# A change to a kernel

A Trainium2 kernel in Tile. Each change is traced through the code before it is run; then its result is given, and at the end why.

## The inputs

From the reference program:

~~~python
D_MODEL = 2048
BATCH = 1
SEQ = 256
DEPTH = 2
GRID_W = 64
N_MEM = 256
EPS = 1e-6
SSM_GROUP = 16
SSM_STATE = 64
SSM_GROUPS = 48
SSM_WIDTH = SSM_GROUPS * SSM_GROUP
DN_HEADS = 6
DN_HEAD_DIM = 128
DN_WIDTH = DN_HEADS * DN_HEAD_DIM
DN_CONV = 5
DN_CHUNK = 64
ATT_HEADS = 8
ATT_KV_HEADS = 2
ATT_HEAD_DIM = 128
ATT_WIDTH = ATT_HEADS * ATT_HEAD_DIM
ATT_KV_WIDTH = ATT_KV_HEADS * ATT_HEAD_DIM
ATT_BLOCK = 128
ROPE_THETA = 10000.0
MEM_HEADS = 4
MEM_HEAD_DIM = 128
MEM_WIDTH = MEM_HEADS * MEM_HEAD_DIM
N_BRANCH = 4
BRANCH_WIDTHS = (SSM_WIDTH, DN_WIDTH, ATT_WIDTH, MEM_WIDTH)
BRANCH_OFFSETS = (0, SSM_WIDTH, SSM_WIDTH + DN_WIDTH, SSM_WIDTH + DN_WIDTH + ATT_WIDTH)
BRANCH_TOTAL = SSM_WIDTH + DN_WIDTH + ATT_WIDTH + MEM_WIDTH
IN_SPLITS = (
    SSM_WIDTH, SSM_WIDTH,
    DN_WIDTH, DN_WIDTH, DN_WIDTH, 2 * DN_HEADS, 2 * DN_HEADS, DN_WIDTH,
    ATT_WIDTH, ATT_KV_WIDTH, ATT_KV_WIDTH, ATT_WIDTH,
    MEM_WIDTH, MEM_WIDTH,
    N_BRANCH * D_MODEL,
)
~~~

The reference program's inputs, by name, type and shape:

~~~text
x: float32 [1, 256, 2048]
mem: float32 [1, 256, 2048]
norm_g: float32 [2, 2048]
w_in: float32 [2, 2048, 16408]
ssm_a_re: float32 [2, 2, 48, 64]
ssm_a_im: float32 [2, 2, 48, 64]
ssm_log_step: float32 [2, 2, 48]
ssm_b_re: float32 [2, 2, 48, 64, 16]
ssm_b_im: float32 [2, 2, 48, 64, 16]
ssm_c_re: float32 [2, 2, 48, 16, 64]
ssm_c_im: float32 [2, 2, 48, 16, 64]
ssm_d: float32 [2, 768]
ssm_w_glu: float32 [2, 768, 768]
ssm_b_glu: float32 [2, 768]
dn_conv: float32 [2, 2304, 5]
dn_a_log: float32 [2, 2, 6]
dn_dt_bias: float32 [2, 2, 6]
dn_norm_g: float32 [2, 128]
attn_q_norm: float32 [2, 128]
attn_k_norm: float32 [2, 128]
mem_norm_g: float32 [2, 2048]
w_mem_kv: float32 [2, 2048, 1024]
w_branch: float32 [2, 3072, 2048]
w_out: float32 [2, 2048, 2048]
final_norm_g: float32 [2048]
~~~

## The kernel

This version passes the check below. Parts that the changes do not touch are left out, as marked.

~~~python
import math
from contextlib import ExitStack
import numpy as np
import concourse.bass as bass
import concourse.tile as tile
from concourse import mybir
F32 = mybir.dt.float32
F32R = mybir.dt.float32r
AF = mybir.ActivationFunctionType
ALU = mybir.AluOpType
AX = mybir.AxisListType
AP = bass.AP
PSUM = bass.MemoryType.PSUM
DRAM = bass.MemoryType.DRAM
D_MODEL = 2048
SEQ = 256
DEPTH = 2
GRID_W = 64
EPS = 1e-6
G_SSM, N_SSM, P_SSM = 48, 64, 16
SSM_W = 768
DN_H = 6
DN_W = 768
ATT_H, KV_H = 8, 2
MEM_H = 4
HD = 128
KT = D_MODEL // 128
NT = SEQ // 128
CW = 1024
NSCR = 13
# ... lines 31 to 35 left out
NSMALL = _o
# ... lines 37 to 40 left out
NCONST = _o
_SPLITS = (("u", 768), ("za", 768), ("dq", 768), ("dk", 768), ("dv", 768), ("da", 12), ("db", 12),
           ("zb", 768), ("aq", 1024), ("ak", 256), ("av", 256), ("zc", 1024), ("mq", 512),
           ("zm", 512), ("gate", 4 * D_MODEL))
OFF = {}
# ... lines 46 to 49 left out
IN_W = _o
BR_OFF = {"A": 0, "B": 768, "C": 1536, "M": 2560}
BR_W = {"A": 768, "B": 768, "C": 1024, "M": 512}
BR_IX = {"A": 0, "B": 1, "C": 2, "M": 3}
class Unit:
    def __init__(self, kind, name, src, nk, layer, idx=0, br=None):
        self.kind, self.name, self.src, self.nk = kind, name, src, nk
        self.layer, self.idx, self.br = layer, idx, br
        self.kpc = {"T": 4, "N": 2, "D": 8}[kind]
        self.cols = {"T": 256, "N": 512, "D": 128}[kind]
        self.nch = -(-nk // self.kpc)
ORDER = ("u gB0 dab mem gB1 mq aq d0 akv gA0 gB2 gB3 zm d1 gpM0 gpM1 gpM2 gpM3 d2 zc gpC0 gpC1 gpC2 gpC3 zb gA1 pB0 pB1 pB3 pB2 glu gA2 za gA3 pA0 pA1 pA2 pA3 out",
         "mem dab d0 u mq aq akv gB2 gB0 gB1 d1 gB3 zm gpM1 gpM0 gpM2 gpM3 d2 zc gpC0 gpC3 gpC1 gA0 gpC2 zb gA2 pB0 gA1 pB3 pB1 glu pB2 za gA3 pA0 pA1 pA2 pA3 out")
def layer_units(layer):
    U = []
    def add(kind, name, src, n=1, **kw):
        w = {"T": 256, "N": 512, "D": 128}[kind]
        for i in range(n // w):
            U.append(Unit(kind, name, (src[0], src[1] + i * w), KT, layer, i, **kw))
    def block(what, br, nb):
        if what == "g":
            U.append(Unit("N", "gate", ("w_in", OFF["gate"] + BR_IX[br] * D_MODEL + nb * 512), KT, layer, nb, br=br))
        else:
            U.append(Unit("N", "prod", ("w_branch", nb * 512, BR_OFF[br]), BR_W[br] // 128, layer, nb, br=br))
# ... lines 74 to 105 left out
def dqkv_tile(j):
    h, t = divmod(j, 3)
    return OFF[("dq", "dk", "dv")[t]] + h * HD
# ... lines 109 to 133 left out
        def put(name, v, p0=0):
            o, n = SMALL[name]
            out[l, p0:p0 + v.shape[0], o:o + n] = v
# ... lines 137 to 149 left out
def pack_s5(inp):
    def f(l):
        dn = lambda v: v[l].transpose(0, 2, 1).reshape(128, G_SSM)
        st = np.broadcast_to(inp["ssm_log_step"][l][:, None, :], (2, N_SSM, G_SSM)).reshape(128, G_SSM)
        d = np.zeros((4, 2, P_SSM, 12, P_SSM), np.float32)
        for i in range(P_SSM):
            d[:, 0, i, :, i] = inp["ssm_d"][l].reshape(12, 4, P_SSM)[:, :, i].T
        b = [inp[n][l].transpose(0, 2, 1, 3).reshape(128, 768) for n in ("ssm_b_re", "ssm_b_im")]
        c = [inp[n][l].transpose(0, 3, 1, 2).reshape(128, 768) for n in ("ssm_c_re", "ssm_c_im")]
        return np.concatenate([dn(inp["ssm_a_re"]), dn(inp["ssm_a_im"]), st, d.reshape(128, 192)] + b + c, 1)
    return np.ascontiguousarray(np.stack([f(l) for l in range(DEPTH)]))
def shape_consts():
    out = np.zeros((128, NCONST), np.float32)
    def put(name, v):
        o, n = CONSTS[name]
        out[:, o:o + n] = v
# ... lines 166 to 178 left out
class Bank:
    def __init__(self, tiles):
        self.free = list(tiles)
    def put(self, *tiles):
        self.free += tiles
class Meter:
    def __init__(self, eng, load, names, per, fixed):
        self._e, self._load, self._names, self._per, self._fixed = eng, load, names, per, fixed
    def __getattr__(self, name):
        f = getattr(self._e, name)
        def call(*args, **kw):
            o = kw.get("in_", kw.get("out", args[0] if args else None))
            if o is not None and name != "dma_start":
                for e in self._names:
                    self._load[e] += self._fixed + self._per * o.free_size()
            return f(*args, **kw)
        return call
class Builder:
    DRAIN = {"V": 1.1, "S": 1}
    LIMIT = {"V": 2.125, "S": 2}
    FLOOR = {"V": 0.7, "S": 0.8}
    RANK = ((3, 2, 4, 5), (5, 2, 4, 3))
    PREP_RANK = (3.5, 2.5)
    LAG = 2
    AHEAD = 2
    def __init__(self, ctx, tc, a, out):
        self.tc, self.nc, self.a, self.out = tc, tc.nc, a, out
        self.ready, self.count, self.acts = set(), {}, {}
# ... lines 207 to 209 left out
        self.V = Meter(tc.nc.vector, self.load, "V", 1.04e-3, 0.06)
        self.S = Meter(tc.nc.scalar, self.load, "S", 0.84e-3, 0.19)
        self.PE = Meter(tc.nc.tensor, self.load, "VS", -0.6e-3, -0.02)
        self.G = tc.nc.gpsimd
        ep = lambda name, bufs=1, **kw: ctx.enter_context(tc.tile_pool(name=name, bufs=bufs, **kw))
# ... lines 215 to 221 left out
        self.t = t = lambda name, shape, dt=F32: self.const.tile(shape, dt, name=name)
        self.banks = Bank([self.psb.tile([128, 512], F32, name=f"bank{i}") for i in range(4)])
# ... lines 224 to 227 left out
        self.gt = t("gt", [128, 2, 512])
# ... lines 229 to 233 left out
        self.x1 = [self.dram.tile([SEQ, D_MODEL], F32, name=f"x{i}") for i in range(1, DEPTH)]
        self.oTd = {br: self.dram.tile([BR_W[br], SEQ], F32, name=f"oT{br}") for br in "ABCM"}
        self.gd = {br: self.dram.tile([4, 128, NT, 512], F32, name=f"gates{br}") for br in "AB"}
    def slot(self, tag, name, shape, dt=F32):
        return self.const.tile(shape, dt, tag=tag, name=name)
    def act_tiles(self, i, name):
        a = self.slot(f"act{i}0", name + "0", [128, 8, 2, 256], F32R)
        return [a[:, 0:4], a[:, 4:8]] + [self.slot(f"act{i}{j}", f"{name}{j}", [128, 4, 2, 256], F32R) for j in (2, 3)]
    def spawn(self, gen, rank=None):
        self.fibers.append([self.tick_no, gen, self.rank if rank is None else rank])
        self.fibers.sort(key=lambda f: f[2])
    def wait(self, key):
        while key not in self.ready:
            yield 1
    def take(self, bank, n):
        while len(bank.free) < n:
            yield 1
        out, bank.free = bank.free[:n], bank.free[n:]
        return out
    def get(self, bank):
        return (yield from self.take(bank, 1))[0]
    def take_now(self, bank, n):
        while len(bank.free) < n:
            self.tick()
        out, bank.free = bank.free[:n], bank.free[n:]
        return out
    def tick(self):
        self.tick_no += 1
        for e in self.load:
            self.load[e] = max(-self.FLOOR[e], self.load[e] - self.DRAIN[e])
        todo, self.deferred = self.deferred, []
        for due, f in todo:
            if due > self.tick_no:
                self.deferred.append((due, f))
                continue
            f = f() if callable(f) else f
            n = "end" if f is None else next(f, "end")
            if n != "end":
                self.deferred.append((self.tick_no + n, f))
        while all(self.load[e] < self.LIMIT[e] for e in self.load):
            f = next((f for f in self.fibers if f[0] <= self.tick_no), None)
            if f is None:
                break
            self.rank = f[2]
# ... lines 278 to 282 left out
    def need(self, key):
        guard = 0
        while key not in self.ready:
            self.tick()
            guard += 1
            assert guard < 100000, f"never ready: {key}"
    def stream_setup(self):
        self.queue, self.units = [], []
        for layer in range(DEPTH):
            self.units.append(layer_units(layer))
            for u in self.units[layer]:
                u.ch0 = len(self.queue)
                for j in range(u.nch):
                    self.queue.append(min(u.kpc, u.nk - j * u.kpc) * u.cols)
        self.raw, self.split = {}, {}
        self.next_raw = self.next_split = 0
    def pump_raw(self, i):
        while self.next_raw <= min(i, len(self.queue) - 1):
            n, w = self.next_raw, self.queue[self.next_raw]
            t = self.rawp.tile([128, CW], F32, tag="raw", name="raw")
            self.nc.sync.dma_start(out=t[:, 0:w], in_=self.a["wpack"][n][:, 0:w])
            self.raw[n] = t
            self.next_raw += 1
    def pump_split(self, i):
        while self.next_split <= min(i, len(self.queue) - 1):
            n, w = self.next_split, self.queue[self.next_split]
            self.pump_raw(n)
            r = self.raw.pop(n)
            hi = self.hip.tile([128, CW], F32R, tag="hi", name="hi")
            lo = self.lop.tile([128, CW], F32R, tag="lo", name="lo")
            self.S.activation(out=hi[:, 0:w], in_=r[:, 0:w], func=AF.Copy)
            self.V.tensor_tensor(out=lo[:, 0:w], in0=r[:, 0:w], in1=hi[:, 0:w].bitcast(F32), op=ALU.subtract)
            self.split[n] = (hi, lo)
            self.next_split += 1
    def run_unit(self, u, act, nt=NT):
        nc = self.nc
        acc = self.psa.tile([128, 2, 512], F32, tag="acc", name="acc")
        k = 0
        for j in range(u.nch):
            n = u.ch0 + j
            self.pump_split(n + self.AHEAD)
            self.pump_raw(n + self.AHEAD + 2)
            hi, lo = self.split.pop(n)
            todo, late, half = [], [], 6 if u.kind == "N" else 12
            for kk in range(min(u.kpc, u.nk - k)):
                c = kk * u.cols
                x = act[k // 4][:, k % 4]
                first, last = k == 0, k == u.nk - 1
                for t in range(2 if u.kind == "N" else u.cols // 128):
                    if u.kind == "N":
                        s = slice(t * 128, (t + 1) * 128)
                        o = acc[:, t, :]
                        hh, lh, hl = (x[:, 0, s], hi[:, c:c + 512]), (x[:, 1, s], hi[:, c:c + 512]), (x[:, 0, s], lo[:, c:c + 512])
                    else:
                        s = slice(c + t * 128, c + (t + 1) * 128)
                        o = acc[:, t, 0:256]
                        hh, lh, hl = (hi[:, s], x[:, 0, :]), (hi[:, s], x[:, 1, :]), (lo[:, s], x[:, 0, :])
                    todo += [(k, o, *hh, first, False), (k, o, *lh, False, False)]
                    late.append((k, o, *hl, False, last))
                k += 1
            todo += late
            for i, (kk, o, w, x, start, stop) in enumerate(todo):
                self.need(u.key + (kk // 4,))
                nc.tensor.matmul(o, w, x, start=start, stop=stop)
                if i == half - 1 or i == len(todo) - 1:
                    self.tick()
        return acc
    def hi_lo(self, hi, lo, src, scale=None):
        if scale is None:
            self.S.activation(out=hi, in_=src, func=AF.Copy)
            self.V.tensor_tensor(out=lo, in0=src, in1=hi.bitcast(F32), op=ALU.subtract)
        else:
            self.S.activation(out=hi, in_=src, func=AF.Copy, scale=scale)
            self.V.scalar_tensor_tensor(out=lo, in0=src, scalar=scale, in1=hi.bitcast(F32),
                                                op0=ALU.mult, op1=ALU.subtract)
    def hi_lo_later(self, *args):
        hi, lo, src = args
        self.S.activation(out=hi, in_=src, func=AF.Copy)
        yield 2
        self.V.tensor_tensor(out=lo, in0=src, in1=hi.bitcast(F32), op=ALU.subtract)
    def T(self, out, in_):
        p = in_.shape[0]
        self.PE.transpose(out=out, in_=in_, identity=self.ident[0:p, 0:p])
    def rsqrt(self, out, in_, mul, eps=EPS, p=-0.5):
        g = self.nc.gpsimd
        g.tensor_scalar(out=out, in0=in_, scalar1=mul, scalar2=eps, op0=ALU.mult, op1=ALU.add)
        e = self.mhalf if p == -0.5 else self.phalf
        g.tensor_tensor(out=out, in0=out, in1=e[0:out.shape[0]].to_broadcast(list(out.shape)), op=ALU.pow)
    def load_consts(self):
        nc = self.nc
        cst = self.t("consts", [128, 640])
        nc.scalar.dma_start(out=cst, in_=self.a["consts"][:, 0:640])
        self.ident, self.maskf, self.maskb = cst[:, 0:128], cst[:, 128:384], cst[:, 384:640]
        self.small_t = self.t("small", [128, NSMALL])
    def load_small(self, l):
        self.nc.scalar.dma_start(out=self.small_t, in_=self.a["small"][l])
    def sm(self, l, name):
        o, n = SMALL[name]
        return self.small_t[:, o:o + n]
    def numbers(self):
        nc = self.nc
        k = self.t("numbers", [128, 3])
        self.mhalf, self.phalf, self.onec = (k[:, i:i + 1] for i in range(3))
        for c, v in ((self.mhalf, -0.5), (self.phalf, 0.5), (self.onec, 1.0)):
            self.V.memset(c, v)
        self.S.activation(out=self.onec, in_=self.onec, func=AF.Square)
    def sum_squares(self, ss, tok, t, i, vector=False):
        s = yield from self.get(self.scr)
        x = tok[:, t, i * 512:(i + 1) * 512]
        if vector:
            self.V.tensor_tensor(out=s, in0=x, in1=x, op=ALU.mult)
            self.V.tensor_reduce(out=ss[:, t, i:i + 1], in_=s, axis=AX.X, op=ALU.add)
        else:
            self.S.activation(out=s, in_=x, func=AF.Square, accum_out=ss[:, t, i:i + 1])
        self.scr.put(s)
    def norm_scale(self, tok, stats, first=False):
        ss, s, r = stats
        self.V.tensor_reduce(out=s, in_=ss, axis=AX.X, op=ALU.add)
        self.rsqrt(r, s, 1.0 / D_MODEL)
        if first:
            self.pump_split(0)
        for q in range(4):
            for t in range(NT):
                x = tok[:, t, q * 512:(q + 1) * 512]
                if t:
                    self.V.tensor_scalar(out=x, in0=x, scalar1=r[:, t:t + 1], scalar2=None, op0=ALU.mult)
                else:
                    self.S.activation(out=x, in_=x, func=AF.Copy, scale=r[:, t:t + 1])
            yield 0
    def to_act(self, act, tok, g, ks, key):
# ... lines 413 to 437 left out
    def load_tokens(self, src, tok, queues):
        v = src.rearrange("(t p) d -> p t d", p=128)
        w = D_MODEL // len(queues)
        for i in range(len(queues)):
            for t in range(NT):
                queues[(i + t) % len(queues)].dma_start(out=tok[:, t, i * w:(i + 1) * w], in_=v[:, t, i * w:(i + 1) * w])
    def norm_act(self, tok, g, act, stats, key):
        first = key == ("xT", 0)
        for t, i in ((0, 0), (0, 1), (1, 0), (1, 1), (1, 2), (1, 3), (0, 2), (0, 3)):
            yield from self.sum_squares(stats[0], tok, t, i, first and (t, i) in ((1, 1), (0, 3)))
            yield 0
        yield from self.norm_scale(tok, stats, first)
        self.acts[key] = act = self.act_tiles(act, key[0])
        yield from self.to_act(act, tok, g, range(0, KT, 2), key)
        self.ready.add(key)
    def attend(self, qT, kT, v, oT, scale, key):
        nc = self.nc
        sc = yield from self.get(self.banks)
# ... lines 456 to 463 left out
        self.V.tensor_reduce(out=st[:, 0:2], in_=sc.rearrange("p (t k) -> p t k", t=2), axis=AX.X, op=ALU.max, negate=True)
# ... lines 465 to 475 left out
        self.V.reciprocal(out=st[:, 6:8], in_=st[:, 4:6])
# ... lines 477 to 502 left out
        self.S.activation(out=o[:, 0:256], in_=ob[:, 0:256], func=AF.Copy, scale=0.5)
# ... lines 504 to 507 left out
    def done(self, key):
        self.count[key] = self.count.get(key, 0) - 1
        if self.count[key] <= 0:
            self.ready.add(key)
    def expect(self, key, n):
        self.count[key] = n
    def mem_fiber(self, l):
        yield from self.wait(("mq", l))
        self.expect(("M", l), MEM_H)
        def heads(hs):
            for h in hs:
                yield from self.attend(self.mqT[:, h], self.kmT[:, h],
                                       lambda kt, h=h: tuple(self.vm[:, kt, i, h * 128:(h + 1) * 128] for i in range(2)),
                                       self.oTd["M"][h * HD:(h + 1) * HD, :], HD ** -0.5, ("M", l))
        self.spawn(heads((0, 2)))
        yield 5
        self.spawn(heads((1, 3)))
    def att_fiber(self, l):
        nc = self.nc
        V = self.V
# ... lines 528 to 557 left out
        cqT = self.slot("y", "cqT", [128, 8, 2, 256], F32R)
        V.tensor_scalar(out=self.att_s, in0=self.att_r[:, :, 0:ATT_H], scalar1=HD ** -0.5, scalar2=None, op0=ALU.mult)
        for t in range(NT):
            for i, (c, w, g) in enumerate(((0, 512, 0), (512, 512, 0), (1024, 256, 1))):
# ... lines 562 to 566 left out
                V.tensor_tensor(out=s[:, 0:w].rearrange("p (h a b) -> p h a b", a=64, b=2),
                                in0=x.rearrange("p (h a b) -> p h a b", a=64, b=2)[:, :, :, ::-1],
                                in1=sa.rearrange("p (h a b) -> p h a b", h=1, b=2).to_broadcast([128, n, 64, 2]), op=ALU.mult)
                V.tensor_tensor(out=x.rearrange("p (h d) -> p h d", d=HD), in0=x.rearrange("p (h d) -> p h d", d=HD),
                                in1=ca.rearrange("p (h d) -> p h d", h=1).to_broadcast([128, n, HD]), op=ALU.mult)
                V.tensor_tensor(out=x, in0=x, in1=s[:, 0:w], op=ALU.add)
                self.scr.put(s)
                yield 1
            for h in range(KV_H):
                x = cq[:, t, 1024 + h * HD:1024 + (h + 1) * HD]
                self.S.activation(out=x, in_=x, func=AF.Copy, scale=self.att_r[:, t, ATT_H + h:ATT_H + h + 1])
            yield from self.hi_lo_later(avs[:, t, 0, :], avs[:, t, 1, :], cq[:, t, 1280:1536])
            yield 0
        on = {}
# ... lines 581 to 599 left out
        def heads(hs):
            for h in hs:
                g = h // (ATT_H // KV_H)
                yield from self.attend(cqT[:, h], ckT[:, g],
                                       lambda kt, g=g: tuple(avs[:, kt, i, g * HD:(g + 1) * HD] for i in range(2)),
                                       self.oTd["C"][h * HD:(h + 1) * HD, :], [self.att_s[:, t, h:h + 1] for t in range(NT)], ("C", l))
# ... lines 606 to 608 left out
    def dn_setup(self):
        t = self.t
        self.hT = t("hT", [128, 6, 256])
        self.Rb = t("Rb", [128, 2, 2, 256])
        self.UA = [t(f"UA{i}", [128, 2, 2, 384]) for i in range(2)]
        self.gcol = t("gcol", [128, NT, 128])
        self.dnst = [t(f"dnst{i}", [128, 16]) for i in range(2)]
        self.dng = t("dng", [128, 4])
        self.Rd = self.dram.tile([2, DN_H, 4, SEQ], F32, name="Rd")
        self.Sd = [self.dram.tile([4, 2, 4, 32, 32], F32, name=f"Sd{i}") for i in range(2)]
        self.Xd = [self.dram.tile([4, 2, 4, 32, 32], F32, name=f"Xd{i}") for i in range(2)]
    def evac_dab(self, u, acc, l):
        self.S.activation(out=self.gcol, in_=acc[:, 0, 0:256].rearrange("p (t r) -> p t r", t=2), func=AF.Copy)
        self.spawn(self.dab_fiber(l))
    def dab_fiber(self, l):
        nc = self.nc
        V, S = self.V, self.S
        z, e, gb = yield from self.take(self.scr, 3)
        src = self.gcol.rearrange("p t r -> p (t r)")
        S.activation(out=gb[64:128, 0:256], in_=src[64:128], func=AF.Tanh, scale=0.5)
        S.activation(out=z[0:64, 0:256], in_=src[0:64], func=AF.Identity, bias=self.sm(l, "dt")[0:64])
        S.activation(out=e[0:64, 0:256], in_=z[0:64, 0:256], func=AF.Abs)
        S.activation(out=e[0:64, 0:256], in_=e[0:64, 0:256], func=AF.Exp, scale=-1.0)
        S.activation(out=e[0:64, 0:256], in_=e[0:64, 0:256], func=AF.Ln, bias=self.onec[0:64])
        S.activation(out=self.dng[0:64, 0:1], in_=self.sm(l, "a_log")[0:64], func=AF.Exp)
        one = e[:, 256:512]
        V.memset(one, 1.0)
        R = self.Rb.rearrange("p a b c -> p (a b) c")
        V.memset(R[0:64], 0.0)
        V.tensor_scalar(out=self.dng[:, 1:2], in0=self.sm(l, "dn_g"), scalar1=-0.5, scalar2=None, op0=ALU.mult)
        yield 2
        V.tensor_scalar(out=gb[64:128, 0:256], in0=gb[64:128, 0:256], scalar1=1.0, scalar2=-0.5, op0=ALU.add, op1=ALU.mult)
        V.scalar_tensor_tensor(out=z[0:64, 0:256], in0=z[0:64, 0:256], scalar=0.0, in1=e[0:64, 0:256], op0=ALU.max, op1=ALU.add)
        V.tensor_scalar(out=z[0:64, 0:256], in0=z[0:64, 0:256], scalar1=self.dng[0:64, 0:1], scalar2=-1.0, op0=ALU.mult, op1=ALU.mult)
        yield 0
        for a in range(4):
            w = 256 - 64 * a
            V.tensor_tensor_scan(out=R[0:6, a, 64 * a:256], data0=one[0:6, 0:w], data1=z[0:6, 64 * a:256],
                                 initial=0.0, op0=ALU.mult, op1=ALU.add)
            w = 64 * a + 64
            V.tensor_tensor_scan(out=R[32:38, a, 0:w][:, ::-1], data0=one[32:38, 0:w], data1=z[32:38, 0:w][:, ::-1],
                                 initial=0.0, op0=ALU.mult, op1=ALU.add)
            V.tensor_copy(out=gb[0:64, 64 * a:64 * a + 64], in_=R[0:64, a, 64 * a:64 * a + 64])
            yield 0
        for d in range(2):
            nc.gpsimd.dma_start(out=self.Rd[d], in_=R[32 * d:32 * d + DN_H])
        self.scr.put(z, e)
        yield self.LAG
        bank = yield from self.get(self.banks)
        for t in range(NT):
            self.T(bank[:, t * 128:(t + 1) * 128], gb[:, t * 128:(t + 1) * 128])
        self.scr.put(gb)
        yield 1
        S.activation(out=self.gcol, in_=bank[:, 0:256].rearrange("p (t r) -> p t r", t=2), func=AF.Copy)
        self.banks.put(bank)
        self.ready.add(("dab", l))
        self.expect(("B", l), DN_H)
    def evac_dqkv(self, u, acc, l):
        V = self.V
        tiles = []
        for i in range(2):
            j = 2 * u.idx + i
            h, t = divmod(j, 3)
            tiles.append((acc[:, i, 0:256], self.hT[:, (h % 2) * 3 + t, :], self.gt[:, 0, 256 * i:256 * i + 256],
                          self.sm(l, "conv")[:, 5 * j:5 * j + 5]))
        for x, c, s, w in tiles:
            self.S.activation(out=c, in_=x, func=AF.Copy, scale=w[:, 2:3])
        yield 1
        for x, c, s, w in tiles:
            for q in (0, 1, 3, 4):
                d = q - 2
                a, b = max(0, -d), 256 - max(0, d)
                V.scalar_tensor_tensor(out=c[:, a:b], in0=x[:, a + d:b + d], scalar=w[:, q:q + 1], in1=c[:, a:b],
                                       op0=ALU.mult, op1=ALU.add)
            yield 1 if c is tiles[0][1] else 2
        for x, c, s, w in tiles:
            self.S.activation(out=s, in_=c, func=AF.Tanh, scale=0.5)
        yield 1
        for x, c, s, w in tiles:
            V.scalar_tensor_tensor(out=c, in0=s, scalar=1.0, in1=c, op0=ALU.add, op1=ALU.mult)
        if u.idx % 3 == 2:
            self.ready.add(("h", l, u.idx // 3))
    def dn_fiber(self, l):
        nc = self.nc
        V, S, G, PE = self.V, self.S, self.G, self.PE
        yield from self.wait(("dab", l))
        yield from self.wait(("prep", l))
        for g in range(DN_H // 2):
            yield from self.wait(("h", l, g))
            hT = self.hT
            if g == 0:
                yield from self.wait(("M", l))
# ... lines 701 to 706 left out
            for i in range(2):
# ... lines 708 to 714 left out
                for q in range(4):
                    self.T(bank[:, q * 128:(q + 1) * 128], hT[:, 3 * i + q // 2, (q % 2) * 128:(q % 2 + 1) * 128])
                yield 1
                s = yield from self.get(self.scr)
# ... lines 719 to 724 left out
                for t in range(NT):
                    self.T(bank[:, t * 128:(t + 1) * 128], hT[:, 3 * i + 2, t * 128:(t + 1) * 128])
                yield 1
                V.tensor_scalar(out=st[:, 0:4], in0=st[:, 0:4], scalar1=0.25, scalar2=EPS, op0=ALU.mult, op1=ALU.add)
                G.tensor_tensor(out=st[:, 4:6], in0=st[:, 2:4], in1=self.phalf.to_broadcast([128, 2]), op=ALU.pow)
                V.tensor_scalar(out=st[:, 6:8], in0=st[:, 2:4], scalar1=4.0, scalar2=None, op0=ALU.mult)
                V.reciprocal(out=st[:, 6:8], in_=st[:, 6:8])
                for d in range(2):
                    V.tensor_tensor(out=st[:, 8 + 2 * d:10 + 2 * d], in0=st[:, 6:8],
                                    in1=self.gcol[:, :, 64 + 32 * d + h], op=ALU.mult)
                yield 0
                for d in range(2):
# ... lines 737 to 796 left out
    def dn_head(self, l, h, UA, T1, vt, st):
        nc = self.nc
        V, S, G, PE = self.V, self.S, self.G, self.PE
        N = UA[:, 1]
        m4 = lambda x: x.rearrange("p (m c) -> p m c", m=4)
        up_, lo_, w_ = yield from self.take(self.scr, 3)
        up, lo, w = m4(up_), m4(lo_), m4(w_)
        V.transpose(out=up_, in_=T1.rearrange("p m c -> p (m c)"))
        S.activation(out=lo, in_=T1, func=AF.Copy)
        yield max(0, self.LAG + 1)
        for n in (32, 64):
# ... lines 808 to 835 left out
            yield self.LAG
        pf = [(up if m < 2 else lo)[:, m, :] for m in range(4)]
        r_ = up_[:, 256:512]
        bank = yield from self.get(self.banks)
# ... lines 840 to 842 left out
        S.activation(out=w[:, 0:4:3, :], in_=bank[:, 0:256].rearrange("p (m c) -> p m c", m=2), func=AF.Copy)
# ... lines 844 to 849 left out
        V.tensor_tensor(out=r_, in0=vt.rearrange("p t d -> p (t d)"), in1=bank[:, 0:256], op=ALU.add)
# ... lines 851 to 856 left out
        S.activation(out=w[:, 1:3, :], in_=bank[:, 0:256].rearrange("p (m c) -> p m c", m=2), func=AF.Copy)
# ... lines 858 to 860 left out
        A = UA[:, 0]
# ... lines 862 to 868 left out
        yield 1
        V.tensor_scalar(out=st[:, 0:2], in0=st[:, 0:2], scalar1=4.0 * EPS * HD, scalar2=None, op0=ALU.mult)
        V.scalar_tensor_tensor(out=st[:, 12:14], in0=st[:, 12:14], scalar=1.0 / HD, in1=st[:, 0:2], op0=ALU.mult, op1=ALU.add)
        G.tensor_tensor(out=st[:, 12:14], in0=st[:, 12:14], in1=self.mhalf.to_broadcast([128, 2]), op=ALU.pow)
        yield 1
        on = w_
        for t in range(NT):
            S.activation(out=on[:, t * 128:(t + 1) * 128], in_=bank[:, t * 128:(t + 1) * 128], func=AF.Copy,
                         scale=st[:, 12 + t:13 + t])
        self.banks.put(bank)
        yield self.LAG
# ... lines 880 to 882 left out
        yield 1
        S.activation(out=on[:, 256:512], in_=bank[:, 0:256], func=AF.Copy, scale=self.dng[:, 1:2])
        self.banks.put(bank)
        nc.scalar.dma_start(out=self.oTd["B"][h * HD:(h + 1) * HD, :], in_=on[:, 256:512])
# ... lines 887 to 889 left out
    def s5_setup(self):
        self.hbg = self.t("hbg", [128, 6])
        self.Ud = self.dram.tile([SSM_W, 8, 32], F32, name="Ud")
        self.Kd = self.dram.tile([12, 128, 352], F32, name="Kd")
        self.Wd = self.dram.tile([128, 2, G_SSM, 128], F32, name="Wd")
        self.Cd = self.dram.tile([12, 128, 2, 512], F32, name="Cd")
        self.Bd = self.dram.tile([12, 128, 2, 512], F32, name="Bd")
        self.lam8 = self.t("lam8", [128, 3, G_SSM])
        self.Yd = self.dram.tile([SSM_W, 8, 32], F32, name="Yd")
    def evac_u(self, u, acc, l):
        for i in range(2):
            self.S.activation(out=self.gt[:, i, 0:256].rearrange("p (j c) -> p j c", j=8),
                              in_=acc[:, i, 0:256].rearrange("p (c j) -> p j c", j=8), func=AF.Copy)
        self.nc.scalar.dma_start(out=self.Ud[u.idx * 256:(u.idx + 1) * 256].rearrange("(m p) j c -> p m (j c)", p=128),
                                 in_=self.gt[:, :, 0:256])
        if u.idx == 2:
            self.ready.add(("u", l))
    def s5_prep(self, l):
        nc = self.nc
        V, S, G, PE = self.V, self.S, self.G, self.PE
        par = self.a["s5"][l]
        u0, u1 = (x.rearrange("p a b c -> p (a b c)") for x in self.UA)
        Bb = [u0[:, 768 * i:768 * (i + 1)].rearrange("p (g i) -> p g i", i=16) for i in range(2)]
        LB, LC = ([u1[:, 768 * j + 384 * i:768 * j + 384 * (i + 1)] for i in range(2)] for j in range(2))
# ... lines 914 to 916 left out
        E = lambda i: P[:, 48 * i:48 * i + 48]
# ... lines 918 to 921 left out
        S.activation(out=lst, in_=lst, func=AF.Exp)
# ... lines 923 to 925 left out
        S.activation(out=mag, in_=mag, func=AF.Exp)
        V.tensor_scalar(out=k, in0=th, scalar1=1.0 / (2.0 * math.pi), scalar2=12582912.0, op0=ALU.mult, op1=ALU.add)
        V.tensor_scalar(out=k, in0=k, scalar1=12582912.0, scalar2=None, op0=ALU.subtract)
        c1 = 6.28125
        c2 = float(np.float32(math.floor((2 * math.pi - c1) * 2 ** 21) / 2 ** 21))
# ... lines 931 to 933 left out
        V.tensor_scalar(out=r, in0=r, scalar1=-3.1415925, scalar2=3.1415925, op0=ALU.max, op1=ALU.min)
        S.activation(out=sh, in_=r, func=AF.Sin, scale=0.5)
        S.activation(out=r, in_=r, func=AF.Sin)
        pw = [x[:, 0:432].rearrange("p (q g) -> p q g", q=9) for x in PW]
# ... lines 938 to 940 left out
        V.tensor_scalar(out=sh, in0=sh, scalar1=-2.0, scalar2=1.0, op0=ALU.mult, op1=ALU.add)
# ... lines 942 to 944 left out
        for n in (1, 2, 4):
            a, b = slice(1, n + 1), slice(n + 1, 2 * n + 1)
            v = lambda x: x[:, 0:n * 48].rearrange("p (q g) -> p q g", q=n)
            last = [x[:, n:n + 1, :].to_broadcast([128, n, 48]) for x in pw]
            tt(v(T1), pw[0][:, a], last[0], ALU.mult)
            tt(v(T2), pw[1][:, a], last[1], ALU.mult)
# ... lines 951 to 955 left out
        for i in range(2):
# ... lines 957 to 961 left out
            yield 0
        S.activation(out=lam8[:, 1, :], in_=pw[1][:, 8, :], func=AF.Copy, scale=-1.0)
        nr, den, x1, x2, cr, ci = E(3), E(4), E(5), E(6), E(7), E(8)
        V.tensor_scalar(out=nr, in0=pw[0][:, 1, :], scalar1=-1.0, scalar2=None, op0=ALU.add)
# ... lines 966 to 969 left out
        V.reciprocal(out=den, in_=den)
# ... lines 971 to 979 left out
        for hf in range(2):
# ... lines 981 to 985 left out
            X = v(PW[0])
# ... lines 987 to 1085 left out
    def s5_fiber(self, l):
        nc = self.nc
        V, S, PE = self.V, self.S, self.PE
# ... lines 1089 to 1099 left out
        def chunk_sums(blocks):
            for b in blocks:
                gs = slice(4 * b, 4 * b + 4)
                W = yield from self.take(self.scr, 2)
# ... lines 1104 to 1186 left out
        Y = self.slot(f"act{aux}2", "s5y", [128, 6, 256])
        sy = self.slot(f"act{aux}0", "sy", [128, 6, 2, 256], F32R)
        nc.sync.dma_start(out=Y, in_=self.Yd.rearrange("(m p) j c -> p m (j c)", p=128))
        V.tensor_scalar(out=self.hbg, in0=self.sm(l, "b_glu"), scalar1=0.5, scalar2=None, op0=ALU.mult)
        yield 8
        def gelu(m):
# ... lines 1193 to 1198 left out
            yield 3
            S.activation(out=s, in_=s, func=AF.Tanh, scale=math.sqrt(2.0 / math.pi))
            yield 1
            V.scalar_tensor_tensor(out=y, in0=s, scalar=1.0, in1=y, op0=ALU.add, op1=ALU.mult)
            self.scr.put(s)
            yield 2
            S.activation(out=sy[:, m:m + 2, 0, :], in_=Y[:, m:m + 2, :], func=AF.Copy, scale=0.5)
            yield 5
            V.scalar_tensor_tensor(out=sy[:, m:m + 2, 1, :], in0=Y[:, m:m + 2, :], scalar=0.5,
# ... lines 1208 to 1214 left out
        self.acts[("sy", l)] = [sy[:, 0:4], sy[:, 4:6]]
        self.expect(("A", l), 3)
        self.ready |= {("sy", l, 0), ("sy", l, 1)}
        if l + 1 < DEPTH:
            yield from self.wait(("B", l))
            self.spawn(self.s5_prep(l + 1), self.PREP_RANK[1])
    def evac_glu(self, u, acc, l):
        S, V = self.S, self.V
        s, o = self.gt[:, 0, :], self.gt[:, 1, :]
        for i in range(2):
            m = 2 * u.idx + i
            S.activation(out=s[:, i * 256:(i + 1) * 256], in_=acc[:, i, 0:256], func=AF.Tanh, scale=0.5, bias=self.hbg[:, m:m + 1])
        y = self.sY[:, 2 * u.idx:2 * u.idx + 2, :].rearrange("p m c -> p (m c)")
        V.scalar_tensor_tensor(out=s, in0=s, scalar=1.0, in1=y, op0=ALU.add, op1=ALU.mult)
        for i in range(2):
            S.activation(out=o[:, i * 256:(i + 1) * 256].rearrange("p (c j) -> p c j", j=8),
                         in_=s[:, i * 256:(i + 1) * 256].rearrange("p (j c) -> p c j", j=8), func=AF.Copy, scale=0.125)
        self.nc.scalar.dma_start(out=self.oTd["A"][u.idx * 256:(u.idx + 1) * 256, :].rearrange("(m p) q -> p m q", p=128),
                                 in_=o.rearrange("p (m q) -> p m q", m=2))
        self.done(("A", l))
    def tok_tile(self, ap):
        return ap.rearrange("p (t d) -> p t d", t=NT)
    def load_mem(self, l, tok, queue):
        if l == 0:
            yield from self.wait(("xT", 0))
        tok = self.tok_tile(tok)
        self.load_tokens(self.a["mem"], tok, (queue,))
        yield 8
        yield from self.norm_act(tok, self.sm(l, "mem_g"), 1 - l % 2, (self.mss, self.ms, self.mr), ("memT", l))
    def layer(self, l):
        self.merged = self.x_new = self.tok_tile(self.xm)
        if l == 0:
            self.spawn(self.norm_act(self.merged, self.sm(0, "norm_g"), 0, (self.nss, self.ns, self.nr), ("xT", 0)))
            self.spawn(self.load_mem(0, self.xm, self.nc.scalar))
            self.spawn(self.s5_prep(0), self.PREP_RANK[0])
        for f, rank in zip((self.mem_fiber, self.dn_fiber, self.att_fiber, self.s5_fiber), self.RANK[min(l, 1)]):
            self.spawn(f(l), rank)
        for u in self.units[l]:
            self.at = l
            if u.name in ("km", "vm"):
                key = ("memT", l)
            elif u.name == "prod":
                key = ("y" + u.br, l)
            elif u.name == "glu":
                key = ("sy", l)
            elif u.name == "out":
                key = ("mT", l)
            else:
                key = ("xT", l)
            u.key = key
            if u.name == "prod" and u.br == "M":
                self.need(("cqT", l))
            if u.name == "dqkv" and u.idx % 3 == 0 and u.idx:
                self.need(("hfree", l, u.idx // 3 - 1))
            if u.name[0] == "z" and u.idx == 0:
                self.need((u.br, l))
            if u.name[0] == "z":
                u.o = self.take_now(self.scr, 1)[0]
                (self.nc.gpsimd if u.br == "A" else self.nc.sync).dma_start(
                    out=u.o.rearrange("p (t q) -> p t q", t=2),
                    in_=self.oTd[u.br][u.idx * 256:(u.idx + 1) * 256, :].rearrange("(t p) q -> p t q", p=128))
            if u.name == "prod" and u.br in self.gd:
                u.gate = self.take_now(self.scr, 2)
                for t in range(NT):
                    self.nc.sync.dma_start(out=u.gate[t], in_=self.gd[u.br][u.idx][:, t, :])
            self.need(key + (0,))
            acc = self.run_unit(u, self.acts[key])
            f = getattr(self, "evac_" + u.name)
            self.deferred.append((0, lambda f=f, u=u, acc=acc: f(u, acc, l)))
    def evac_km(self, u, acc, l):
        if u.idx == 0:
            self.kmT = self.slot("kv0", "kmT", [128, MEM_H, 2, 256], F32R)
            self.vm = self.slot("kv1", "vm", [128, NT, 2, 512], F32R)
        d = self.kmT[:, 2 * u.idx:2 * u.idx + 2]
        yield from self.hi_lo_later(d[:, :, 0, :], d[:, :, 1, :], acc[:, :, 0:256])
    def evac_vm(self, u, acc, l):
        yield from self.hi_lo_later(self.vm[:, :, 0, :], self.vm[:, :, 1, :], acc)
        self.ready.add(("kvm", l))
    def evac_mq(self, u, acc, l):
        if u.idx == 0:
            aux = 1 - l % 2
            self.mqT = self.slot(f"act{aux}2", "mqT", [128, MEM_H, 2, 256], F32R)
            pt = self.slot(f"act{aux}3", "pt", [128, 2, 2, 512], F32R)
            self.scrR = Bank([pt[:, i] for i in range(2)])
        d = self.mqT[:, 2 * u.idx:2 * u.idx + 2]
        yield from self.hi_lo_later(d[:, :, 0, :], d[:, :, 1, :], acc[:, :, 0:256])
        if u.idx == 1:
            self.ready.add(("mq", l))
    def evac_aq(self, u, acc, l):
        self.cq = self.xm[:, 0:NT * 1536].rearrange("p (t d) -> p t d", t=NT)
        self.S.activation(out=self.cq[:, :, u.idx * 512:(u.idx + 1) * 512], in_=acc, func=AF.Copy)
    def evac_akv(self, u, acc, l):
        self.S.activation(out=self.cq[:, :, 1024:1536], in_=acc, func=AF.Copy)
        self.ready.add(("akv", l))
    def evac_zm(self, u, acc, l):
        if u.name == "zm" and u.idx == 0:
            self.y = self.slot(f"act{1 - l % 2}2", "ym", [128, 4, 2, 256], F32R)
            self.acts[("yM", l)] = [self.y]
        elif u.name == "zc" and u.idx == 0:
            self.y = self.slot("y", "y", [128, 8, 2, 256], F32R)
            for br in "ABC":
                self.acts[("y" + br, l)] = [self.y[:, 0:4], self.y[:, 4:8]]
        z = acc[:, :, 0:256]
        s, o = (x.rearrange("p (t c) -> p t c", t=2) for x in (self.gt[:, u.idx % 2, :], u.o))
        y = self.y[:, 2 * u.idx:2 * u.idx + 2]
        self.S.activation(out=s, in_=z, func=AF.Tanh, scale=0.5)
        yield 0
        self.V.scalar_tensor_tensor(out=s, in0=s, scalar=1.0, in1=z, op0=ALU.add, op1=ALU.mult)
        self.V.tensor_tensor(out=s, in0=s, in1=o, op=ALU.mult)
        self.scr.put(u.o)
        yield 1
        yield from self.hi_lo_later(y[:, :, 0, :], y[:, :, 1, :], s)
        if u.idx % 2 or (u.idx + 1) * 256 == BR_W[u.br]:
            self.ready.add(("y" + u.br, l, u.idx // 2))
    evac_zc = evac_za = evac_zb = evac_zm
    def evac_gate(self, u, acc, l):
        self.S.activation(out=self.gt, in_=acc, func=AF.Tanh, scale=0.5)
        if u.br in self.gd:
            self.nc.scalar.dma_start(out=self.gd[u.br][u.idx], in_=self.gt)
    def evac_prod(self, u, acc, l):
        V = self.V
        m = self.merged[:, :, u.idx * 512:(u.idx + 1) * 512]
        stored = u.br in self.gd
        for t in range(NT) if stored else (slice(0, NT),):
            g = u.gate[t] if stored else self.gt
            o = m if u.br == "M" else g
            V.scalar_tensor_tensor(out=o, in0=g, scalar=1.0, in1=acc[:, t], op0=ALU.add, op1=ALU.mult)
# ... lines 1342 to 1390 left out
    def finish(self):
        V = self.V
        V.tensor_reduce(out=self.ns, in_=self.nss, axis=AX.X, op=ALU.add)
# ... lines 1394 to 1403 left out
    def final_gain(self, i):
        for t in range(NT):
            x = self.x_new[:, t, i * 512:(i + 1) * 512]
            self.V.tensor_tensor(out=x, in0=x, in1=self.fg[:, i * 512:(i + 1) * 512], op=ALU.mult)
    def build(self):
        self.load_tokens(self.a["x"], self.tok_tile(self.xm), (self.nc.sync, self.nc.scalar))
        self.numbers()
        self.load_consts()
        self.load_small(0)
        self.stream_setup()
        self.dn_setup()
        self.s5_setup()
        for l in range(DEPTH):
            self.layer(l)
        self.need("end")
        while self.fibers:
            self.tick()
def emit(tc, a, out):
    with ExitStack() as ctx:
        b = Builder(ctx, tc, a, out)
        with tc.manual_schedule():
            b.build()
def host_arrays(inputs):
    inp = {k: np.asarray(v) for k, v in inputs.items()}
    arr = {"wpack": pack_weights(inp), "small": pack_small(inp), "consts": shape_consts(),
           "x": np.ascontiguousarray(inp["x"][0]), "mem": np.ascontiguousarray(inp["mem"][0]),
           "final_norm_g": inp["final_norm_g"], "s5": pack_s5(inp)}
    return arr
def kernel(**inputs):
    import concourse.bacc as bacc
    from concourse.bass_utils import run_bass_kernel_spmd
    arrays = host_arrays(inputs)
    nc = bacc.Bacc("TRN2", target_bir_lowering=False, num_devices=1)
    a = {k: nc.dram_tensor(k, v.shape, F32, kind="ExternalInput").ap() for k, v in arrays.items()}
    out = nc.dram_tensor("out", (SEQ, D_MODEL), F32, kind="ExternalOutput").ap()
    with tile.TileContext(nc) as tc:
        emit(tc, a, out)
    r = run_bass_kernel_spmd(nc, [arrays], core_ids=[0])
    return r.results[0]["out"].reshape(1, SEQ, D_MODEL)
~~~

## The check

Each version is built for the chip and then run in the instruction-level simulator with its race detector on. The run must end, and the outputs must be finite and agree with the reference within bounds. A version can fail by a data race, a semaphore race, a deadlock, NaN or inf, wrong values, a read of memory that it has not written, or a refusal by the build. The simulator fills memory that was never written with NaN and refuses most reads of bytes that still belong to an earlier tile. Tile gives a tile its slot at its first write; tiles of one tag take their slots in the order in which the code first writes them, while other ready work may be reordered; a deadlock over slots is found when the kernel is built.

## Change 1, to the kernel above

~~~diff
--- before.py
+++ after.py
@@ -323,7 +323,7 @@
             self.pump_split(n + self.AHEAD)
             self.pump_raw(n + self.AHEAD + 2)
             hi, lo = self.split.pop(n)
-            todo, late, half = [], [], 6 if u.kind == "N" else 12
+            todo, late, half = [], [], 6 if u.kind == "N" else 8
             for kk in range(min(u.kpc, u.nk - k)):
                 c = kk * u.cols
                 x = act[k // 4][:, k % 4]
@@ -335,9 +335,12 @@
                         hh, lh, hl = (x[:, 0, s], hi[:, c:c + 512]), (x[:, 1, s], hi[:, c:c + 512]), (x[:, 0, s], lo[:, c:c + 512])
                     else:
                         s = slice(c + t * 128, c + (t + 1) * 128)
-                        o = acc[:, t, 0:256]
-                        hh, lh, hl = (hi[:, s], x[:, 0, :]), (hi[:, s], x[:, 1, :]), (lo[:, s], x[:, 0, :])
-                    todo += [(k, o, *hh, first, False), (k, o, *lh, False, False)]
+                        o = acc[:, t, 256:512]
+                        hl = (lo[:, s], x[:, 0, :])
+                    if u.kind == "N":
+                        todo += [(k, o, *hh, first, False), (k, o, *lh, False, False)]
+                    else:
+                        todo.append((k, acc[:, t, :].rearrange("p (i c) -> p i c", i=2), hi[:, s], x, first, False))
                     late.append((k, o, *hl, False, last))
                 k += 1
             todo += late
@@ -360,6 +363,10 @@
         self.S.activation(out=hi, in_=src, func=AF.Copy)
         yield 2
         self.V.tensor_tensor(out=lo, in0=src, in1=hi.bitcast(F32), op=ALU.subtract)
+    def fold(self, out, acc, nt=2):
+        self.S.activation(out=out, in_=acc[:, 0:nt, 256:512], func=AF.Copy)
+        yield 1
+        self.V.tensor_tensor(out=out, in0=acc[:, 0:nt, 0:256], in1=out, op=ALU.add)
     def T(self, out, in_):
         p = in_.shape[0]
         self.PE.transpose(out=out, in_=in_, identity=self.ident[0:p, 0:p])
@@ -618,7 +625,8 @@
         self.Sd = [self.dram.tile([4, 2, 4, 32, 32], F32, name=f"Sd{i}") for i in range(2)]
         self.Xd = [self.dram.tile([4, 2, 4, 32, 32], F32, name=f"Xd{i}") for i in range(2)]
     def evac_dab(self, u, acc, l):
-        self.S.activation(out=self.gcol, in_=acc[:, 0, 0:256].rearrange("p (t r) -> p t r", t=2), func=AF.Copy)
+        yield from self.fold(self.gcol.rearrange("p (i t) r -> p i (t r)", i=1), acc, 1)
+        yield 1
         self.spawn(self.dab_fiber(l))
     def dab_fiber(self, l):
         nc = self.nc
@@ -666,15 +674,15 @@
     def evac_dqkv(self, u, acc, l):
         V = self.V
         tiles = []
+        xs = self.gt[:, 1, :].rearrange("p (i c) -> p i c", i=2)
         for i in range(2):
             j = 2 * u.idx + i
             h, t = divmod(j, 3)
-            tiles.append((acc[:, i, 0:256], self.hT[:, (h % 2) * 3 + t, :], self.gt[:, 0, 256 * i:256 * i + 256],
+            tiles.append((xs[:, i, :], self.hT[:, (h % 2) * 3 + t, :], self.gt[:, 0, 256 * i:256 * i + 256],
                           self.sm(l, "conv")[:, 5 * j:5 * j + 5]))
+        yield from self.fold(xs, acc)
         for x, c, s, w in tiles:
-            self.S.activation(out=c, in_=x, func=AF.Copy, scale=w[:, 2:3])
-        yield 1
-        for x, c, s, w in tiles:
+            V.tensor_scalar(out=c, in0=x, scalar1=w[:, 2:3], scalar2=None, op0=ALU.mult)
             for q in (0, 1, 3, 4):
                 d = q - 2
                 a, b = max(0, -d), 256 - max(0, d)
@@ -897,9 +905,14 @@
         self.lam8 = self.t("lam8", [128, 3, G_SSM])
         self.Yd = self.dram.tile([SSM_W, 8, 32], F32, name="Yd")
     def evac_u(self, u, acc, l):
+        b = self.gt[:, :, 256:512]
+        self.S.activation(out=b, in_=acc[:, :, 256:512], func=AF.Copy)
+        yield 1
         for i in range(2):
-            self.S.activation(out=self.gt[:, i, 0:256].rearrange("p (j c) -> p j c", j=8),
-                              in_=acc[:, i, 0:256].rearrange("p (c j) -> p j c", j=8), func=AF.Copy)
+            self.V.tensor_tensor(out=self.gt[:, i, 0:256].rearrange("p (j c) -> p j c", j=8),
+                                 in0=acc[:, i, 0:256].rearrange("p (c j) -> p j c", j=8),
+                                 in1=b[:, i, :].rearrange("p (c j) -> p j c", j=8), op=ALU.add)
+        yield 1
         self.nc.scalar.dma_start(out=self.Ud[u.idx * 256:(u.idx + 1) * 256].rearrange("(m p) j c -> p m (j c)", p=128),
                                  in_=self.gt[:, :, 0:256])
         if u.idx == 2:
@@ -1221,9 +1234,12 @@
     def evac_glu(self, u, acc, l):
         S, V = self.S, self.V
         s, o = self.gt[:, 0, :], self.gt[:, 1, :]
+        sv = s.rearrange("p (i c) -> p i c", i=2)
+        S.activation(out=sv, in_=acc[:, :, 256:512], func=AF.Copy)
+        V.tensor_tensor(out=sv, in0=acc[:, :, 0:256], in1=sv, op=ALU.add)
         for i in range(2):
             m = 2 * u.idx + i
-            S.activation(out=s[:, i * 256:(i + 1) * 256], in_=acc[:, i, 0:256], func=AF.Tanh, scale=0.5, bias=self.hbg[:, m:m + 1])
+            S.activation(out=s[:, i * 256:(i + 1) * 256], in_=s[:, i * 256:(i + 1) * 256], func=AF.Tanh, scale=0.5, bias=self.hbg[:, m:m + 1])
         y = self.sY[:, 2 * u.idx:2 * u.idx + 2, :].rearrange("p m c -> p (m c)")
         V.scalar_tensor_tensor(out=s, in0=s, scalar=1.0, in1=y, op0=ALU.add, op1=ALU.mult)
         for i in range(2):
@@ -1286,7 +1302,10 @@
             self.kmT = self.slot("kv0", "kmT", [128, MEM_H, 2, 256], F32R)
             self.vm = self.slot("kv1", "vm", [128, NT, 2, 512], F32R)
         d = self.kmT[:, 2 * u.idx:2 * u.idx + 2]
-        yield from self.hi_lo_later(d[:, :, 0, :], d[:, :, 1, :], acc[:, :, 0:256])
+        s = self.gt[:, u.idx % 2, :].rearrange("p (i c) -> p i c", i=2)
+        yield from self.fold(s, acc)
+        yield 1
+        yield from self.hi_lo_later(d[:, :, 0, :], d[:, :, 1, :], s)
     def evac_vm(self, u, acc, l):
         yield from self.hi_lo_later(self.vm[:, :, 0, :], self.vm[:, :, 1, :], acc)
         self.ready.add(("kvm", l))
@@ -1297,7 +1316,10 @@
             pt = self.slot(f"act{aux}3", "pt", [128, 2, 2, 512], F32R)
             self.scrR = Bank([pt[:, i] for i in range(2)])
         d = self.mqT[:, 2 * u.idx:2 * u.idx + 2]
-        yield from self.hi_lo_later(d[:, :, 0, :], d[:, :, 1, :], acc[:, :, 0:256])
+        s = self.gt[:, u.idx % 2, :].rearrange("p (i c) -> p i c", i=2)
+        yield from self.fold(s, acc)
+        yield 1
+        yield from self.hi_lo_later(d[:, :, 0, :], d[:, :, 1, :], s)
         if u.idx == 1:
             self.ready.add(("mq", l))
     def evac_aq(self, u, acc, l):
@@ -1314,13 +1336,14 @@
             self.y = self.slot("y", "y", [128, 8, 2, 256], F32R)
             for br in "ABC":
                 self.acts[("y" + br, l)] = [self.y[:, 0:4], self.y[:, 4:8]]
-        z = acc[:, :, 0:256]
         s, o = (x.rearrange("p (t c) -> p t c", t=2) for x in (self.gt[:, u.idx % 2, :], u.o))
         y = self.y[:, 2 * u.idx:2 * u.idx + 2]
-        self.S.activation(out=s, in_=z, func=AF.Tanh, scale=0.5)
-        yield 0
-        self.V.scalar_tensor_tensor(out=s, in0=s, scalar=1.0, in1=z, op0=ALU.add, op1=ALU.mult)
-        self.V.tensor_tensor(out=s, in0=s, in1=o, op=ALU.mult)
+        yield from self.fold(s, acc)
+        self.V.tensor_tensor(out=o, in0=s, in1=o, op=ALU.mult)
+        yield 1
+        self.S.activation(out=s, in_=s, func=AF.Tanh, scale=0.5)
+        yield 1
+        self.V.scalar_tensor_tensor(out=s, in0=s, scalar=1.0, in1=o, op0=ALU.add, op1=ALU.mult)
         self.scr.put(u.o)
         yield 1
         yield from self.hi_lo_later(y[:, :, 0, :], y[:, :, 1, :], s)
~~~

### Trace

1. The diff, hunk by hunk.
 - `run_unit`: `half` for kinds T and D goes from 12 to 8. The hi·xhi and hi·xlo matmuls become one 512-column matmul into the whole bank `acc[:, t, :]`. The late lo·xhi goes to `acc[:, t, 256:512]`.
 - New `fold`: ScalarE copies columns 256:512 out, one tick passes, VectorE adds columns 0:256.
 - `evac_dab`: now a generator that folds into `gcol`, then spawns.
 - `evac_dqkv`: folds into `gt[:, 1]`; the centre tap moves to VectorE.
 - `evac_u`: now a generator; uses `gt[:, :, 256:512]` as scratch.
 - `evac_glu`: folds in place in `gt[:, 0]`.
 - `evac_km`, `evac_mq`: fold into `gt[:, u.idx % 2]`, then `hi_lo_later`.
 - `evac_zm` (also zc, za, zb): fold into `s`, multiply `o` in place, then tanh.

2. Accumulation bits, T unit with nk=16, bank t=0. At k=0, `todo.append((k, acc[:, t, :].rearrange(...), hi[:, s], x, first, False))` has start=True. It clears the bank's bits, writes 512 columns and sets their bits. k=1, 2, 3 add over 512 columns. Then four late matmuls add lo·xhi into 256:512, where the bits are set. Chunk 1 (k=4..7) carries start=False throughout and adds. At k=15 the last late matmul carries stop=True. Result: columns 0:256 hold the sum of hi·xhi, and 256:512 hold hi·xlo + lo·xhi. Only one start reaches each bank, so no second group clears it.

3. Does it matter that columns 0:256 never see a matmul with stop=True? The Trainium skill says `last_mm` behaves as 0x0 and has no observable effect, and that a synchronised read of a partial sum is allowed. The stop is issued in that same bank, and every reader follows it in program order. On the printed facts the values are complete.

4. Operand legality. `x = act[k // 4][:, k % 4]` is [128, 2, 256], 512 moving elements, in the same F32R type as the weights. The output is 512 fp32, exactly one bank. N units already stream 512 columns of F32R. For D, `u.cols // 128` is 1, so only `acc[:, 0]` is used and the weight slice is `hi[:, c:c+128]`. Legal.

5. Is the lo plane of `x` ready when the first wide matmul reads it? The removed list placed `lh`, which reads `x[:, 1, :]`, directly after `hh`, with no tick between for the first pair and under the same `self.need(u.key + (kk // 4,))`. For printed producers, `evac_zm` adds its key only after `hi_lo_later` has issued both planes. In `s5_fiber`, the visible `sy` lo write precedes `self.ready |= {("sy", l, 0), ("sy", l, 1)}`. `to_act` is left out, but its key already had to cover both planes. Closed.

6. Tick counts. A full T chunk had 16+8=24 matmuls with ticks at indices 11 and 23; now it has 8+8=16, with ticks at 7 and 15. D has 8+8=16: two ticks again. The second chunk of glu (nk=6) has 4+4=8, where index 7 is both the half and the end, and the `or` gives one tick; before it was 12 with index 11, also one. So T is 8 ticks, D is 4, glu is 3, unchanged.

7. Generators as evacuations. `f = f() if callable(f) else f`, then `n = "end" if f is None else next(f, "end")`: a generator is entered on its first tick and reappended with `tick_no + n`. `evac_dab` and `evac_u` have yields, so calling them returns a generator that is driven. `deferred` is not subject to the load limit, so the delays are exact.

8. `gt` is now held across ticks, and Tile orders by program order only. Can a later evacuation overwrite live data? Take a unit finishing at tick T, its evacuation starting at T+1.
 - dqkv: yields 1, 1, 2, 1, last use at T+6. The next T unit takes 8 ticks, so its evacuation starts at T+9 at the earliest. d0 is followed by akv in layer 0 and u in layer 1; d1 by a gate or an M gate block; d2 by zc. The next T or N unit is far enough away in each case.
 - u: yields 1, 1, last use at T+3; the successors are u, gB0 or mq.
 - km and mq: yields 1, 1, 2, last use at T+5, in alternating halves.
 - z: yields 1, 1, 1, 1, 2, last use at T+7; next z evacuation at T+9, and it takes the other half.
 - zb is followed in layer 1 by a gate, 16 ticks. pB and pA products take 6 ticks, so an evacuation may start at T+7; it comes after the z entry in the list, and its printed lines use `u.gate`, not `gt`, for stored branches.
 - glu does everything in one call, so 3-tick spacing is harmless.

9. Does a T unit come between an M or C gate and its product, which reads `self.gt`? The tokens `gpM0` and `gpC0` name gate and product together. The expansion lines of `layer_units` are left out. Before the change dqkv wrote `gt[:, 0]` and z wrote either half, so an interposed unit of those kinds would already have hit that data. The newly touched halves belong to dqkv, u, km and mq, none of which stands inside such a token, between a gate and its product.

10. `fold` shapes and engines. ScalarE reads `acc[:, 0:2, 256:512]` to SBUF; VectorE takes `in0` from PSUM and `in1` from SBUF, a single PSUM input. For dab, `gcol` [128, 2, 128] viewed with i=1 is [128, 1, 256], matching `acc[:, 0:1, ...]`. The VectorE add depends on the ScalarE result, so the two cannot be on the bank together. The add rewrites `in1` elementwise at the same addresses.

11. Values.
 - z: before, (tanh(z/2)+1)·z·o. Now s=z, o=z·o, s=tanh(s/2), s=(s+1)·o. Equal. `self.scr.put(u.o)` comes after the last read of `o`.
 - dqkv: `xs[:, i, :]` is the whole sum, written by both halves of `fold` before the first `tensor_scalar`. `c` gets x·w[2], then the other four taps; the tanh target `gt[:, 0]` does not overlap `xs` in `gt[:, 1]`.
 - u: `b[:, i, :]` and `in0` use the same (c j) view, and the output is columns 0:256, disjoint from `b`.
 - glu: `sv` block i is `s[:, i*256:(i+1)*256]`, matching the tanh slices and their bias.
 - Units whose evacuation reads the full `acc` (aq, akv, vm, gate, prod) must be N, whose layout is untouched. `evac_out` is left out; the use of `acc` there cannot be checked.

12. Slots and `acc` lifetime. The second fold step is two ticks after the unit ends, before even a 4-tick unit finishes, so `acc` readers are issued early; dqkv releases it sooner than before. First writes of `kmT` and `mqT` come two ticks later, and `ym` or `y` a few. The `pt` tag is separate from `mqT`, and users of `mqT` wait on `("mq", l)`, added after its last write. cqT and y share tag "y", but zc first passes `self.need((u.br, l))`. No new cycle appears.

13. Later ready keys: `("u", l)`, `("mq", l)` and the `("y" + u.br, l, u.idx // 2)` keys of `evac_zm`, each two ticks later, and the `dab_fiber` spawn two ticks later. Waiters loop on the key with `yield 1`, and `need` allows 100000 ticks.

14. Weighing. No fault follows from a printed line. The riskiest new access is the dqkv conv reading `xs` in `gt[:, 1]` over several ticks; the 8-tick unit against a 5-tick span closes it. Residual doubt lies in unseen users of `gt` and in how the simulator treats the half without a stop flag. The forecast is a pass.

Verdict before the run: it passes the check (chance of passing: 85 in 100).

### Result

The version passed the check. It also gave the right result on a Trainium2 chip.

## Why change 1 passed

A near version was refused by the build:

~~~text
AssertionError: Matmult output 0 (acc_197): the access pattern [[1024, 128], [0, 2], [1, 256]] ([step, count] pairs, steps in elements) names some elements more than once. No semaphore wait can go between two writes of one instruction, and bass does not define which of them stays (an accumulating DMA loses additions). Name each element once, or split the instruction into several, each waiting for the one before to complete.
  line 1428, in emit: b.build()
  line 1420, in build: self.layer(l)
  line 1284, in layer: acc = self.run_unit(u, self.acts[key])
  line 349, in run_unit: nc.tensor.matmul(o, w, x, start=start, stop=stop)
~~~

From that version to this one (the hunks that bear on the fault; 6 others are left out):

~~~diff
--- before.py
+++ after.py
@@ -336,10 +336,10 @@
                     else:
                         s = slice(c + t * 128, c + (t + 1) * 128)
-                        o = acc[:, t, 0:256]
+                        o = acc[:, t, 256:512]
                         hl = (lo[:, s], x[:, 0, :])
                     if u.kind == "N":
                         todo += [(k, o, *hh, first, False), (k, o, *lh, False, False)]
                     else:
-                        todo.append((k, acc[:, t:t + 1, 0:256].to_broadcast([128, 2, 256]), hi[:, s], x, first, False))
+                        todo.append((k, acc[:, t, :].rearrange("p (i c) -> p i c", i=2), hi[:, s], x, first, False))
                     late.append((k, o, *hl, False, last))
                 k += 1
@@ -364,4 +364,8 @@
         yield 2
         self.V.tensor_tensor(out=lo, in0=src, in1=hi.bitcast(F32), op=ALU.subtract)
+    def fold(self, out, acc, nt=2):
+        self.S.activation(out=out, in_=acc[:, 0:nt, 256:512], func=AF.Copy)
+        yield 1
+        self.V.tensor_tensor(out=out, in0=acc[:, 0:nt, 0:256], in1=out, op=ALU.add)
     def T(self, out, in_):
         p = in_.shape[0]
@@ -901,7 +906,12 @@
         self.Yd = self.dram.tile([SSM_W, 8, 32], F32, name="Yd")
     def evac_u(self, u, acc, l):
+        b = self.gt[:, :, 256:512]
+        self.S.activation(out=b, in_=acc[:, :, 256:512], func=AF.Copy)
+        yield 1
         for i in range(2):
-            self.S.activation(out=self.gt[:, i, 0:256].rearrange("p (j c) -> p j c", j=8),
-                              in_=acc[:, i, 0:256].rearrange("p (c j) -> p j c", j=8), func=AF.Copy)
+            self.V.tensor_tensor(out=self.gt[:, i, 0:256].rearrange("p (j c) -> p j c", j=8),
+                                 in0=acc[:, i, 0:256].rearrange("p (c j) -> p j c", j=8),
+                                 in1=b[:, i, :].rearrange("p (c j) -> p j c", j=8), op=ALU.add)
+        yield 1
         self.nc.scalar.dma_start(out=self.Ud[u.idx * 256:(u.idx + 1) * 256].rearrange("(m p) j c -> p m (j c)", p=128),
                                  in_=self.gt[:, :, 0:256])
@@ -1225,7 +1235,10 @@
         S, V = self.S, self.V
         s, o = self.gt[:, 0, :], self.gt[:, 1, :]
+        sv = s.rearrange("p (i c) -> p i c", i=2)
+        S.activation(out=sv, in_=acc[:, :, 256:512], func=AF.Copy)
+        V.tensor_tensor(out=sv, in0=acc[:, :, 0:256], in1=sv, op=ALU.add)
         for i in range(2):
             m = 2 * u.idx + i
-            S.activation(out=s[:, i * 256:(i + 1) * 256], in_=acc[:, i, 0:256], func=AF.Tanh, scale=0.5, bias=self.hbg[:, m:m + 1])
+            S.activation(out=s[:, i * 256:(i + 1) * 256], in_=s[:, i * 256:(i + 1) * 256], func=AF.Tanh, scale=0.5, bias=self.hbg[:, m:m + 1])
         y = self.sY[:, 2 * u.idx:2 * u.idx + 2, :].rearrange("p m c -> p (m c)")
         V.scalar_tensor_tensor(out=s, in0=s, scalar=1.0, in1=y, op0=ALU.add, op1=ALU.mult)
~~~

The riskiest line is the wide matmul in `run_unit`. It streams `x`, a [128, 2, 256] operand holding both planes, through one `hi[:, s]` weight, so its output needs 512 places. The output `acc[:, t, :].rearrange("p (i c) -> p i c", i=2)` supplies them: 512 separate fp32 elements, one whole 2 KiB bank. At k=0 the start clears and sets bits over those columns. Later matmuls add, and the late `(lo[:, s], x[:, 0, :])` lands in `acc[:, t, 256:512]`. `fold` then adds columns 0:256 to columns 256:512; `evac_u` and `evac_glu` do the same add inline.

The near version wrote `acc[:, t:t + 1, 0:256].to_broadcast([128, 2, 256])`. Both planes were aimed at the same 256 columns, so that the matmul itself would sum them, and the two evacuations whose old lines are printed, `evac_u` and `evac_glu`, read only those columns. This is the printed pattern `[[1024, 128], [0, 2], [1, 256]]`: step 0, count 2. The builder's message gives the deciding rule: one instruction may not name an output element twice, since no wait can stand between the two writes. The Trainium skill's page on DMA states that rule for a DMA destination. What the chip does with the refused matmul was not run.

The trace in hindsight. The forecast was right. Steps 2 and 4 decided it: step 4 counts the output as 512 fp32 in one bank, and step 2 gives each half its own sums, with one start per bank. Neither asks outright whether an output element is named twice, but 512 moving columns onto 512 places answers it. The pass settles the doubt of steps 3 and 14 about columns 0:256 never getting a stop flag, in the simulator and, by the right result, on the chip. Step 5 leaned partly on the left-out `to_act`, step 9 on the left-out lines of `layer_units`, and step 11 on the left-out `evac_out`.

To carry over. When two matmuls that add into the same columns are merged into one with a wider moving operand, check that the output pattern gives every streamed column its own PSUM element, with no step of 0, and that each reader of the result then adds the parts.
